# A change to a kernel

A Trainium2 kernel in raw Bass. Each change is traced through the code before it is run; then its result is given, and at the end why.

## The inputs

From the reference program:

~~~python
D_MODEL = 1024
BATCH = 1
SEQ = 256
DEPTH = 2
GRID_W = 64
CTX_LEN = 256
NORM_EPS = 1e-6
ROPE_THETA = 10000.0
Q_BLOCK = 128
GDN_HEADS = 8
GDN_DK = 64
GDN_DV = 64
GDN_CONV = 5
GDN_CHUNK = 64
GDN_QK_W = GDN_HEADS * GDN_DK
GDN_V_W = GDN_HEADS * GDN_DV
MLA_HEADS = 8
MLA_NOPE = 64
MLA_ROPE = 32
MLA_V = 64
MLA_Q_LORA = 256
MLA_KV_LORA = 128
NA_HEADS = 8
NA_DIM = 64
NA_WIN_H = 8
NA_WIN_W = 16
NA_W = NA_HEADS * NA_DIM
GQA_HEADS = 8
GQA_KV_HEADS = 2
GQA_DIM = 64
D_FF = -(-(8 * D_MODEL) // (3 * 256)) * 256
EVEN_SPLITS = (2 * GDN_QK_W + GDN_V_W, GDN_V_W, 2 * GDN_HEADS, 2 * GDN_HEADS, MLA_Q_LORA, MLA_KV_LORA, MLA_ROPE)
ODD_SPLITS = (NA_W, NA_W, NA_W, GQA_HEADS * GQA_DIM, GQA_KV_HEADS * GQA_DIM, GQA_KV_HEADS * GQA_DIM)
IN_EVEN = sum(EVEN_SPLITS)
IN_ODD = sum(ODD_SPLITS)
MIX_EVEN = GDN_V_W + MLA_HEADS * MLA_V
MIX_ODD = NA_W + GQA_HEADS * GQA_DIM
N_EVEN = (DEPTH + 1) // 2
N_ODD = DEPTH // 2
HEAD_DIM = 64
ATTN_WIDTH = D_MODEL // 2
KV_HEADS = 2
def setup_inputs(seed=0):
    out = dict(first_inputs(seed))
    for name, value in second_inputs(seed + 1).items():
        if name != "x":
            out[name + "_2"] = value
    return out
def setup_inputs(seed=0):
    import zlib
    import numpy as np
    out = dict(_drawn_inputs(seed))
    spreads = {}
    factors = {'mla_q_norm': 4.703,
     'mla_kv_norm': 2.98,
     'na_rpb': 12.351,
     'gqa_q_norm': 4.458,
     'gqa_k_norm': 4.477,
     'conv_ln_b_2': 4.665,
     'gdn_out_norm': 2.921}
    for name, (base, spread) in spreads.items():
        noise = np.random.default_rng([zlib.crc32(name.encode()), seed]).standard_normal(out[name].shape)
        drawn = base * np.exp(spread * noise) if base else spread * noise
        out[name] = jnp.asarray(drawn.astype(out[name].dtype))
    for name, factor in factors.items():
        out[name] = (out[name] * factor).astype(out[name].dtype)
    return out
~~~

## The kernel

This version passes the check below. Parts that the changes do not touch are left out, as marked.

~~~python
from contextlib import ExitStack
from dataclasses import dataclass
import concourse.bass as bass
from concourse import mybir
import numpy as np
F32 = mybir.dt.float32
I32 = mybir.dt.int32
ALU = mybir.AluOpType
ACT = mybir.ActivationFunctionType
AX = mybir.AxisListType.X
P = 128
D = 1024
KT = D // P
S = 256
T2 = 2 * S
GRID = 64
FF = 2816
# ... lines 18 to 23 left out
CB = 16
# ... lines 25 to 28 left out
SPARSE_ATTENTION = 7168
def columns(width, start=0):
    return [list(range(start + P * i, start + P * (i + 1))) for i in range(width // P)]
# ... lines 32 to 38 left out
def pack_tiles(w, tiles, rows=None):
    rows = np.arange(w.shape[0]) if rows is None else rows
    out = []
    for t in tiles:
        t = np.array(t)
        b = np.zeros((len(rows), P), np.float32)
        b[:, t >= 0] = w[rows][:, t[t >= 0]]
        out.append(b.reshape(-1, P, P))
    return np.concatenate(out)
def pack_rows(w, tiles):
    b = pack_tiles(w, tiles)
    n = len(tiles)
    return np.ascontiguousarray(b.reshape(n, -1, P, P).transpose(1, 0, 2, 3)).reshape(-1, P, P)
# ... lines 52 to 57 left out
def weight_blocks(x):
# ... lines 59 to 68 left out
    out.append(np.zeros((-sum(len(a) for a in out) % CB, P, P), np.float32))
    out.append(mods[5])
# ... lines 71 to 82 stand in the diff
        out.append((in_quarters, interleaved)[i](pack_tiles(x["w_ffn_gate"][i], columns(FF)), pack_tiles(x["w_ffn_up"][i], columns(FF)), KT))
        out.append(np.zeros((-sum(len(a) for a in out) % CB, P, P), np.float32))
# ... lines 85 to 175 left out
    at, out = 0, {}
# ... lines 177 to 205 left out
    def __init__(self, sem):
        self.sem, self.n = sem, 0
    def reserve(self, k):
        b = self.n
        self.n += k
        return b
def need(eng, deps):
    for sig, count in deps:
        if count > 0:
            eng.wait_ge(sig.sem, count)
class Plan:
    ENGINES = ("sync", "gpsimd", "scalar", "vector", "tensor")
    def __init__(self, nc, ctx, const_at, vector_at, n_blocks):
# ... lines 219 to 226 left out
        self.psum = ctx.enter_context(nc.psum_tensor("banks", [P, 8, 512], F32))
# ... lines 228 to 230 left out
        self.last_use = {}
        self.steps = {"vector": self.counter("vector_order"), "scalar": self.counter("scalar_order"), "gpsimd": self.counter("gpsimd_order")}
    def sbuf(self, name, n, dt=F32):
        return self.ctx.enter_context(self.nc.sbuf_tensor(name, [P, n], dt))[:, :]
    def counter(self, name):
        if name not in self.counters:
            self.counters[name] = Counter(self.ctx.enter_context(self.nc.semaphore(name)))
        return self.counters[name]
    def c(self, name):
        at, n = self.const_at[name]
        return self.const[:, at:at + n]
    def v(self, name):
        at, n = self.vector_at[name]
        return self.vec[:, at:at + n]
    def bank(self, n, width=512):
        return self.psum[:, n, 0:width]
    def next_blocks(self, n, done):
        first = self.taken
        self.taken += n
# ... lines 250 to 255 stand in the diff
        c = i // CB
        if c > self.seen_chunk:
            pe.wait_ge(self.chunk_arrived[c % RING].sem, 16 * (c // RING + 1))
            self.seen_chunk = c
    def add(self, **programs):
        self.programs.append(programs)
# ... lines 262 to 269 left out
def matmul_stage(K, n_m, n_k, rhs, T, evac, deps, who=None, k_ready=None, rows=None, banks=(0, 1, 2, 3), squares=False):
    who = who or (lambda m: "scalar")
    made, out = K.counter("products"), {e: K.counter(f"taken_out_by_{e}") for e in ("scalar", "vector")}
    b = made.reserve(n_m)
    after = []
# ... lines 275 to 277 left out
    first = [K.next_blocks(n_k, (made, b + m + 1)) for m in range(n_m)]
# ... lines 279 to 317 left out
    K.add(tensor=tensor, scalar=taker("scalar"), vector=sum_squares if squares else taker("vector"))
# ... lines 319 to 324 left out
def token_stage(K, n_k, width, lhs, n_t, evac, deps, banks=(0, 1, 2, 3)):
    made, out = K.counter("products"), K.counter("taken_out_by_scalar")
    b, e = made.reserve(1), out.reserve(n_t)
    n = -(-width // P)
    first = K.next_blocks(n_k * n, (made, b + 1))
    def tensor(pe):
        need(pe, deps)
        for k in range(n_k):
            K.arrived(pe, first + k * n)
            for t in range(n_t):
                mm = pe.matmul(K.bank(banks[t], width), lhs(k, t), K.block(first + k * n, n)[:, 0:width], start=(k == 0), stop=(k == n_k - 1))
        mm.then_inc(made.sem, 1)
    def scalar(act):
        act.wait_ge(made.sem, b + 1)
        for t in range(n_t):
            evac(act, t, K.bank(banks[t], width)).then_inc(out.sem, 1)
    K.add(tensor=tensor, scalar=scalar)
    return [(out, e + n_t)]
def scale_stage(K, groups, T, lhs, scale, apply, deps, eps="eps", n_apply=None, src_ready=None, sums=None):
# ... lines 344 to 352 left out
        for g, tiles in enumerate(groups):
# ... lines 354 to 370 left out
        for g, tiles in enumerate(groups):
# ... lines 372 to 384 left out
    K.add(scalar=scalar, tensor=tensor, vector=vector)
    return applied, ap, [(applied, ap + (n_apply or len(groups)))]
def token_norm(K, sums, T, apply, deps):
# ... lines 388 to 390 left out
    total, root, inverse = K.psum[:, 4, 0:nt], K.token_root[:, 0:nt], K.token_inverse[:, 0:nt]
    def scalar(act):
        act.wait_ge(summed.sem, su + 1)
        act.activation(root, total, ACT.Sqrt, bias=K.c("eps"), scale=1.0 / D).then_inc(rooted.sem, 1)
    def tensor(pe):
        need(pe, deps)
        for t in range(nt):
            mm = pe.matmul(total[:, t:t + 1], sums[:, t * P:t * P + P], K.c("ones")[:, 0:1], start=True, stop=True)
        mm.then_inc(summed.sem, 1)
        pe.wait_ge(inverted.sem, iv + 1)
        for t in range(nt):
            mm = pe.matmul(K.bank(5)[:, t * P:t * P + P], inverse[:, t:t + 1].to_broadcast([P, P]), K.c("ident"), start=True, stop=True)
        mm.then_inc(spread.sem, 1)
    def vector(dve):
        dve.wait_ge(rooted.sem, ro + 1)
        dve.reciprocal(inverse, root).then_inc(inverted.sem, 1)
        dve.wait_ge(spread.sem, sp + 1)
        apply(dve, 0, K.bank(5, T), lambda ins: ins.then_inc(applied.sem, 1))
    K.add(scalar=scalar, tensor=tensor, vector=vector)
# ... lines 410 to 416 stand in the diff
    def apply(dve, g, r, emit):
        for k in range(KT):
            for hf in halves:
                o = hf * S - lo
# ... lines 421 to 426 stand in the diff
        for k in range(KT):
            act.wait_ge(applied.sem, ap + k + 1)
            for hf in halves:
                o = hf * S - lo
                ins = act.activation(out[:, k, o:o + S], out[:, k, o:o + S], ACT.Identity, bias=shift(k, hf))
            ins.then_inc(shifted.sem, 1)
    K.add(scalar=scalar)
    return (lambda k: [(shifted, b + k + 1)]), [(shifted, b + KT)]
def residual(K, h, T, lo, y, gain, deps):
# ... lines 436 to 448 left out
    applied, ap, ready = token_norm(K, K.sums[:, 0:T], T, apply, deps)
    return ready, lambda k: [(applied, ap + k + 1)]
class Modulation:
    def __init__(self, K, layer, n, silu, mod, product_bank, turned_bank, row=None):
        self.K, self.layer, self.n, self.silu, self.mod = K, layer, n, silu, mod
        self.banks = product_bank, turned_bank
        self.sig = [K.counter(x) for x in ("mod_product", "mod_kept", "mod_turned", "mod_added")]
        self.at = [x.reserve(1 if i else KT) for i, x in enumerate(self.sig)]
        self.first = [K.next_blocks(16, (self.sig[0], self.at[0] + k + 1)) for k in range(KT)]
        self.row = K.root[:, self.at[1] % 2, :] if row is None else row
    def after(self, i):
        return [(self.sig[i], self.at[i] + (1 if i else KT))]
    def product(self, pe, lo=0, hi=KT):
# ... lines 462 to 479 left out
    def add(self, dve):
        need(dve, self.after(2))
        bias = self.K.v("b_mod").rearrange("p (l n j m) -> p l n j m", l=2, n=3, j=4)[:, self.layer, self.n]
        two = self.K.bank(self.banks[1]).rearrange("p (m j c x) -> p j m c x", m=4, j=4, c=2)[:, :, :, :, 0]
        out = self.mod[:, self.layer, 16 * self.n:16 * self.n + 16, :].rearrange("p (j m) c -> p j m c", j=4)
        dve.tensor_tensor(out=out, in0=two, in1=bc(bias, 3, 2), op=ALU.add).then_inc(self.sig[3].sem, 1)
def first_norm(K, h, piece, gains, gain, shift, out, tokens_ready, rest_of_constants):
    counts = {"squared": KT, "summed": 1, "rooted": 1, "row_inverses": 1, "n_unit": KT, "n_gains": 1, "n_by_scalar": KT // 2, "n_by_vector": KT // 2}
    sg = {n: K.counter(n) for n in counts}
    at = {n: sg[n].reserve(c) for n, c in counts.items()}
    r = K.inverse[:, 0, :]
    halves = lambda k: [(out[:, k, hf * S:hf * S + S], gain(k, hf), shift(k, hf)) for hf in range(2)]
    def tensor(pe):
        piece.product(pe, 0, 4)
        for k in range(KT):
            pe.wait_ge(sg["squared"].sem, at["squared"] + k + 1)
            mm = pe.matmul(K.bank(5), K.c("ones"), out[:, k, :], start=(k == 0), stop=(k == KT - 1))
        mm.then_inc(sg["summed"].sem, 1)
        piece.product(pe, 4, KT)
        piece.turn(pe)
# ... lines 500 to 504 left out
        act.activation(r, K.bank(5), ACT.Sqrt, bias=K.c("eps"), scale=1.0 / D).then_inc(sg["rooted"].sem, 1)
# ... lines 506 to 528 left out
    K.add(tensor=tensor, scalar=scalar, vector=vector)
# ... lines 530 to 536 left out
    K.add(vector=vector)
# ... lines 538 to 546 left out
def attention_stage(K, rounds, outs, deps, buf, beside=None):
# ... lines 548 to 550 left out
    sg = {x: K.counter(x) for x in names}
    at = {x: sg[x].reserve(c) for x, c in names.items()}
# ... lines 553 to 556 left out
    maximum, total, inverse = small[:, 0:4], small[:, 4:8], small[:, 8:12]
# ... lines 558 to 561 left out
        nk = rounds[r].n // P
        eng.wait_ge(sg["turned"].sem, at["turned"] + i + 1)
        if r >= 2:
            eng.wait_ge(sg["weighed"].sem, at["weighed"] + r - 1)
        o, ps = probT[:, i % 4, 0:nk, :], K.bank(4 + j, rounds[r].n).rearrange("p (k n) -> p k n", k=nk)
        ins = eng.tensor_copy(o, ps) if by[i] else eng.activation(o, ps, ACT.Copy)
# ... lines 568 to 592 left out
                mm.then_inc(sg["turned"].sem, 1)
# ... lines 594 to 625 left out
                act.wait_ge(sg["turned"].sem, at["turned"] + i - 3)
# ... lines 627 to 640 left out
    def vector(dve):
        for r in range(len(rounds) + 2):
# ... lines 643 to 656 left out
            if r >= 5 and (r - 2) % 4 == 3:
# ... lines 658 to 661 left out
                ps, iv = (a.rearrange("p (a n) -> p a n", a=o.shape[1]) for a in (K.bank(6), spread))
                dve.tensor_tensor(out=o, in0=ps, in1=iv, op=ALU.mult).then_inc(sg["group_out"].sem, 1)
    K.add(tensor=tensor, scalar=scalar, vector=vector)
    return [(sg["group_out"], at["group_out"] + len(outs))]
def rope_stage(K, items, rot, T, deps, tmp):
    turned, done = K.counter("rotated"), K.counter("roped")
    n = len(items)
    b, e = turned.reserve(n), done.reserve(n)
    def tensor(pe):
        need(pe, deps)
        for i, (x, lo, hi, *_) in enumerate(items):
            if i >= 2:
                pe.wait_ge(done.sem, e + i - 1)
            pe.matmul(K.psum[lo:hi, 4 + i % 2, 0:T], rot[lo:hi, lo:hi], x, start=True, stop=True).then_inc(turned.sem, 1)
    def vector(dve):
        step = K.in_turn(dve, "vector")
        need(dve, deps)
        for i, (x, lo, hi, cos, sin, out) in enumerate(items):
            dve.wait_ge(turned.sem, b + i + 1)
# ... lines 681 to 683 left out
            ins.then_inc(done.sem, 1)
            if i < n - 1:
                dve.wait_ge(done.sem, e + i + 1)
    K.add(tensor=tensor, vector=vector)
    return [(done, e + n)]
class TokenProjection:
# ... lines 690 to 702 stand in the diff
        self.at = {c: self.sg[c].reserve(x) for c, x in counts.items()}
        self.begin = K.taken
# ... lines 705 to 711 left out
    def hit(self, name, i):
        return (self.sg[name], self.at[name] + i)
# ... lines 714 to 717 left out
    def add_weights(self, dve, p, name="vector"):
        K, sg = self.K, self.sg
# ... lines 720 to 733 left out
        lo, hi = self.groups[g]
# ... lines 735 to 745 left out
        K, n = self.K, self.n
# ... lines 747 to 760 left out
        return pe.matmul(self.bank[i], left, b, start=(p == 0), stop=(p == n - 1))
    def pairs(self, pe, lo, hi, banks_free=None):
# ... lines 763 to 772 left out
            mm.then_inc(self.sg["f_products"].sem, 1)
# ... lines 774 to 778 left out
            self.product(pe, n - 1, i).then_inc(self.sg["f_products"].sem, 1)
    def turn(self, pe, tiles):
        scaled = {2: ("taken_out_by_vector", 1), 3: ("taken_out_by_vector", 2), 0: ("taken_out_by_vector", 3), 1: ("taken_out_by_scalar", 1)}
        for half in (1, 0):
            for k in tiles:
# ... lines 784 to 786 left out
                if not half:
                    mm.then_inc(self.sg["turned"].sem, 1)
    def norm(self, act):
        sg, y = self.sg, self.y
        sums, partial, root, inverse = self.K.token_sum, self.K.token_partial, self.K.token_root[:, 0:2], self.K.token_inverse[:, 0:2]
        need(act, [self.final(1)])
        act.activation(y[:, 0], self.bank[1], ACT.Copy).then_inc(sg["f_first"].sem, 1)
        for j, q in enumerate((0, 3, 2, 1)):
# ... lines 795 to 797 left out
            act.activation(self.junk[:, j % 2], y[:, q], ACT.Square, accum_out=sums[:, q:q + 1]).then_inc(sg["squared"].sem, 1)
            if j >= 2:
                half = 3 - j
                need(act, [self.hit("summed", 1)])
                need(act, [self.hit("squared", j + 1)])
                act.activation(root[:, half:half + 1], sums[:, q:q + 1], ACT.Sqrt, bias=partial[:, half:half + 1], scale=1.0 / D).then_inc(sg["rooted"].sem, 1)
        need(act, [self.hit("row_inverses", 2)])
# ... lines 805 to 811 stand in the diff
        need(dve, [self.final(6)])
        step(add(1, 0, 6))
        add(0, 0, 2).then_inc(sg["f_quarters"].sem, 1)
# ... lines 815 to 818 left out
        add(3, 2, 5).then_inc(sg["f_quarters"].sem, 1)
        need(dve, [self.final(4)])
        add(2, 2, 4).then_inc(sg["f_quarters"].sem, 1)
        need(dve, [self.hit("squared", 2)])
# ... lines 823 to 828 stand in the diff
            dve.reciprocal(iv, root[:, half:half + 1]).then_inc(sg["row_inverses"].sem, 1)
            need(dve, [self.hit("row_inverses", 2 - half)])
            for q in (2, 3) if half else (0,):
                dve.tensor_scalar(y[:, q], y[:, q], iv, None, ALU.mult).then_inc(sg["taken_out_by_vector"].sem, 1)
    def residual(self, dve, h, gain, tiles):
        lo = self.half * S
        for k in tiles:
            need(dve, [self.hit("turned", k // 2 * 2 + 2)])
            x = h[:, k, lo:lo + S]
            dve.scalar_tensor_tensor(out=x, in0=self.tile(k), scalar=gain(k, self.half), in1=x, op0=ALU.mult, op1=ALU.add).then_inc(self.sg["applied"].sem, 1)
    def run(self, h, gain, banks_free):
        self.reserve_tail()
        def tensor(pe):
            self.pairs(pe, 0, self.n - 2, {3: banks_free})
            self.last(pe)
            self.turn(pe, range(KT))
        def vector(dve):
# ... lines 846 to 851 stand in the diff
        return self.done()
    def done(self):
# ... lines 854 to 859 stand in the diff
        self.K, self.wide, self.u = K, wide, R.u.rearrange("p (k n) -> p k n", k=KT)
        z = quarters.rearrange("p i n -> p (i n)")
        m = Area(R.m)
        first, second = ([m.get(4, P) for _ in range(3)] for _ in range(2))
        rest = Area(R.u)
        later = [[rest.get(hi - lo, P) for _ in range(3)] for lo, hi in self.GROUPS[1:]]
        third = [m.get(4, P), m.get(4, P), z[:, 0:512].rearrange("p (i n) -> p i n", n=P)]
# ... lines 867 to 880 stand in the diff
        sg = {c: K.counter(c) for c in counts}
        at = {c: sg[c].reserve(x) for c, x in counts.items()}
        b.reserve_tail()
        hit = lambda name, i: (sg[name], at[name] + i)
# ... lines 885 to 891 stand in the diff
                if i:
                    need(pe, [a.hit("applied", 2 * i)])
                a.turn(pe, range(2 * i, 2 * i + 2))
                b.pairs(pe, 2 + i, 3 + i)
            for k in range(KT):
                need(pe, [hit("squared", k + 1)])
                mm = pe.matmul(K.bank(3, S), K.c("ones"), self.squares[:, k], start=(k == 0), stop=(k == KT - 1))
# ... lines 899 to 904 stand in the diff
            need(act, [a.hit("applied", KT)])
            for k in range(KT):
                act.activation(self.squares[:, k], h[:, k, 0:S], ACT.Square).then_inc(sg["squared"].sem, 1)
            need(act, [hit("summed", 1)])
            act.activation(root, K.bank(3, S), ACT.Sqrt, bias=K.c("eps"), scale=1.0 / D).then_inc(sg["rooted"].sem, 1)
            for k in range(KT):
                need(act, [hit("applied", k + 1)])
                act.activation(u[:, k, 0:S], u[:, k, 0:S], ACT.Identity, bias=next_shift(k, 0)).then_inc(sg["shifted"].sem, 1)
            b.norm(act)
        def vector(dve):
# ... lines 915 to 920 left out
                if p in (4, 6, 8):
                    b.add_tokens(dve, p // 2 - 2)
# ... lines 923 to 931 stand in the diff
            for k in range(KT):
                dve.scalar_tensor_tensor(out=u[:, k, 0:S], in0=h[:, k, 0:S], scalar=next_gain(k, 0), in1=inverse, op0=ALU.mult, op1=ALU.mult).then_inc(sg["applied"].sem, 1)
# ... lines 934 to 939 stand in the diff
def feed_forward(K, u, T, n_f, hidden, tmp, deps, k_ready, parts):
    made, gated, mixed = K.counter("pairs"), K.counter("gated"), K.counter("hidden")
    b, g, h = made.reserve(2 * n_f), gated.reserve(n_f), mixed.reserve(n_f)
    first = []
    for f in range(n_f):
        first += [K.next_blocks(KT, (made, b + 2 * f + 1)), K.next_blocks(KT, (made, b + 2 * f + 2))]
    def tensor(pe):
        need(pe, deps)
        for i in range(2 * n_f):
            if i >= 4:
                pe.wait_ge(mixed.sem, h + i // 2 - 1)
            for k in range(KT):
                if i == 0:
                    need(pe, k_ready(k))
                K.arrived(pe, first[i] + k)
                mm = pe.matmul(K.bank(i % 4, T), K.block(first[i] + k), u[:, k, 0:T], start=(k == 0), stop=(k == KT - 1))
            mm.then_inc(made.sem, 1)
    def scalar(act):
        for f in range(n_f):
            act.wait_ge(made.sem, b + 2 * f + 1)
            if f >= 2:
                act.wait_ge(mixed.sem, h + f - 1)
            act.activation(tmp[:, f % 2, 0:T], K.bank(2 * f % 4, T), ACT.Silu).then_inc(gated.sem, 1)
    groups = [(lo, min(lo + 4, n_f // 2)) for lo in range(0, n_f // 2, 4)]
    sums, weight_sums, y = parts
    down = TokenProjection(K, hidden, n_f, by_group(sums, groups), weight_sums, y, lambda k: [(mixed, h + k + 1)], groups)
# ... lines 966 to 975 left out
    K.add(tensor=tensor, scalar=scalar, vector=vector)
    return down, [(mixed, h + n_f)]
class WideFeedForward:
    H = KT // 2
    def __init__(self, K, u, n_f, hidden, token_sums, sums, quarters, first_out):
        self.K, self.u, self.n = K, u, n_f
        self.hidden, self.t, self.s, self.z, self.p1 = hidden, token_sums, sums, quarters, first_out
        counts = {"f_weights": n_f, "f_tokens": 4, "f_products": n_f, "f_first": n_f, "f_quarters": n_f, "f_gate": n_f // 2, "f_hidden": n_f // 2}
        self.sg = {c: K.counter(c) for c in counts}
        self.at = {c: self.sg[c].reserve(x) for c, x in counts.items()}
        self.begin = K.taken
        assert self.begin % CB == 0
        for p in range(n_f):
            K.next_blocks(CB, (self.sg["f_products"], self.at["f_products"] + p + 1))
# ... lines 990 to 995 left out
        K, sg, at = self.K, self.sg, self.at
# ... lines 997 to 999 left out
            dve.wait_ge(sg["f_products"].sem, at["f_products"] + p - 1)
# ... lines 1001 to 1007 left out
    def hit(self, name, i):
        return (self.sg[name], self.at[name] + i)
    def ready(self, k):
        return [self.hit("f_hidden", k // 2 + 1)]
    def run(self, deps, k_ready, second_half, meanwhile, down):
        K, sg, at, H, u, n = self.K, self.sg, self.at, self.H, self.u, self.n
# ... lines 1014 to 1028 left out
                    pe.wait_ge(sg["f_quarters"].sem, at["f_quarters"] + p - 1)
# ... lines 1030 to 1044 left out
            product(0, 4).then_inc(sg["f_products"].sem, 1)
# ... lines 1046 to 1049 left out
            product(1, 4).then_inc(sg["f_products"].sem, 1)
# ... lines 1051 to 1053 left out
                product(p, 3).then_inc(sg["f_products"].sem, 1)
        def scalar(act):
            for p in range(n):
                act.wait_ge(sg["f_products"].sem, at["f_products"] + p + 1)
                if p:
                    act.wait_ge(sg["f_quarters"].sem, at["f_quarters"] + p)
                act.activation(self.p1, self.outs(p)[1], ACT.Copy).then_inc(sg["f_first"].sem, 1)
                if p % 2 == 0:
                    act.wait_ge(sg["f_quarters"].sem, at["f_quarters"] + p + 1)
# ... lines 1063 to 1068 stand in the diff
            dve.wait_ge(sg["f_tokens"].sem, at["f_tokens"] + 2)
            dve.tensor_tensor(out=t2, in0=u[:, H:, S:], in1=t1, op=ALU.subtract).then_inc(sg["f_tokens"].sem, 1)
# ... lines 1071 to 1074 left out
            for p in range(n):
                o = self.outs(p)
                dve.wait_ge(sg["f_first"].sem, at["f_first"] + p + 1)
# ... lines 1078 to 1084 left out
                dve.tensor_tensor(out=z[:, 1:3], in0=z[:, 1:6:4], in1=o["3,4"], op=ALU.add).then_inc(sg["f_quarters"].sem, 1)
                if p % 2:
                    dve.wait_ge(sg["f_quarters"].sem, at["f_quarters"] + p + 1)
# ... lines 1088 to 1091 left out
                else:
                    down.a.add_weights(dve, p + 2 - n)
# ... lines 1094 to 1100 stand in the diff
    def get(self, *shape):
        n = int(np.prod(shape))
        for r in self.regions:
            if r[1] + n <= r[0].shape[-1]:
                ap = r[0][:, r[1]:r[1] + n]
                r[1] += n
                if len(shape) == 1:
                    return ap
                names = "abcd"[:len(shape)]
                return ap.rearrange(f"p ({' '.join(names)}) -> p {' '.join(names)}", **{x: y for x, y in zip(names, shape)})
        raise ValueError(f"no room for {shape}: {[(r[0].shape, r[1]) for r in self.regions]}")
# ... lines 1112 to 1119 left out
    sg = {n: K.counter(n) for n in per}
    at = {n: sg[n].reserve(c * NP) for n, c in per.items()}
# ... lines 1122 to 1437 left out
    K.add(tensor=tensor, scalar=scalar, vector=vector, gpsimd=gpsimd)
    return [(sg[n], at[n] + per[n] * NP) for n in ("g_o_out", "g_uw_out")] + fills[-1].after(3)
def even_projections(K, R, u, k_ready, qkvT, gate, qd, kvd, kpe, ktok, vtok, pads, conv, narrow, low_squares):
    G = R.gate
# ... lines 1442 to 1444 left out
    NF = 19
# ... lines 1446 to 1448 left out
    sg = {n: K.counter(n) for n in counts}
    at = {n: sg[n].reserve(c) for n, c in counts.items()}
    gates_first = K.next_blocks(KT, (sg["e_gates"], at["e_gates"] + 1))
    first = [K.next_blocks(KT, (sg["e_product"], at["e_product"] + f + 1)) for f in range(NF)]
    ab = K.bank(7, 384).rearrange("p (t n) -> p t n", t=4)
    sums = K.bank(7, 256)
# ... lines 1455 to 1564 left out
        act.activation(lg, lg, ACT.Exp, scale=-1.0).then_inc(sg["e_small"].sem, 1)
# ... lines 1566 to 1669 left out
    K.add(tensor=tensor, scalar=scalar, vector=vector, gpsimd=gpsimd)
# ... lines 1671 to 1680 left out
    ready = [(sg[n], at[n] + counts[n]) for n in ("e_last", "e_factors", "e_key", "e_unit", "e_turn_out")]
    return ready, [(sg["e_low"], at["e_low"] + 2)], last
def output_norm(K, O, gate, deps):
    squared, summed, rooted, done = (K.counter(n) for n in ("o_square", "o_sum", "o_root", "o_gated"))
# ... lines 1685 to 1688 left out
    def tensor(pe):
        for i in range(4):
            pe.wait_ge(squared.sem, sq + i + 1)
            pe.matmul(K.bank(4 + i), K.c("halves"), squares[i], start=True, stop=True).then_inc(summed.sem, 1)
    def scalar(act):
        need(act, deps)
        for i in range(4):
            act.activation(squares[i], O[:, i, :], ACT.Square).then_inc(squared.sem, 1)
        for i in range(4):
            act.wait_ge(summed.sem, su + i + 1)
            act.activation(roots[i], K.bank(4 + i), ACT.Sqrt, bias=K.c("eps"), scale=1.0 / 64).then_inc(rooted.sem, 1)
# ... lines 1700 to 1708 left out
    K.add(tensor=tensor, scalar=scalar)
    return [(done, dn + 16)], [(rooted, ro + 4)], beside
def even_mixer(K, R, u, k_ready, mod_pieces):
    T = T2
    area = Area(R.arena)
# ... lines 1714 to 1718 left out
    G = R.gate
    ya = Area(R.y)
    B = {"ktok": ya.get(4, 512), "vtok": ya.get(4, 512)}
    projected, low_ready, last_gate = even_projections(K, R, u, k_ready, qkvT, gate, qd, kvd, kpe, B["ktok"], B["vtok"], pads, conv,
                                                       R.extra[:, 0:P].rearrange("p (t n) -> p t n", t=4), R.extra[:, 512:1024])
    early = Area(R.arena[:, 10240:], R.m[:, 2048:], K.square.rearrange("p i n -> p (i n)"), K.inverse.rearrange("p i n -> p (i n)"))
# ... lines 1725 to 1746 left out
    K.add(gpsimd=clear_states)
    ready = projected + [(zero, z + 1)]
    pairs = (((0, 0), (1, 1)), ((0, 1), (1, 0)), ((0, 2), (1, 3)), ((0, 3), (1, 2)))
    ready = delta_stage(K, B, G, pairs, [mod_pieces.pop(0)(6, 7) for _ in pairs], last_gate, ready)
# ... lines 1751 to 1756 left out
    values = ma.get(4, 512)
    buf = attention_buffers(K, ma)
    tmp = ma.get(2, 2, S)
    ready = latent_up(K, qd, kvd, kpe, q, k, values, tmp, ready + low_ready, rooted, normalise)
# ... lines 1761 to 1767 left out
    ready = attention_stage(K, rounds, outs, ready, buf, lambda dve, r: normalise(dve, r + 8))
# ... lines 1769 to 1771 left out
    sg = {n: K.counter(n) for n in counts}
    at = {n: sg[n].reserve(c) for n, c in counts.items()}
# ... lines 1774 to 1844 left out
    K.add(tensor=tensor, scalar=scalar, vector=vector, gpsimd=gpsimd)
    return [(sg["l_taken"], at["l_taken"] + 16), (sg["l_roped"], at["l_roped"] + 4), (spread, sp + 16)]
def attention_buffers(K, area):
    return area.get(4, 512), area.get(4, 4, P), K.small, area.get(512)
def head_squares(K, gq, gk, deps):
    made = K.counter("h_squares")
    b = made.reserve(2)
    def scalar(act):
        need(act, deps)
        act.activation(K.square.rearrange("p i n -> p (i n)"), gq.rearrange("p i n -> p (i n)"), ACT.Square).then_inc(made.sem, 1)
        act.activation(K.inverse[:, 1], gk[:, 0], ACT.Square).then_inc(made.sem, 1)
    K.add(scalar=scalar)
    return [(made, b + 2)]
def head_norms(K, gq, gk, scaled_gain, tmp, squares_made):
    counts = {"h_sums": 1, "h_roots": 1, "h_normed": 2, "h_turned": 1, "h_roped": 1}
    sg = {n: K.counter(n) for n in counts}
    at = {n: sg[n].reserve(c) for n, c in counts.items()}
# ... lines 1862 to 1869 left out
    def scalar(act):
        act.wait_ge(sg["h_sums"].sem, at["h_sums"] + 1)
        act.activation(flat, K.psum[:, 4:6, :].rearrange("p i n -> p (i n)"), ACT.Sqrt, bias=K.c("eps"), scale=1.0 / 64)
        act.activation(K.inverse[:, 0], K.bank(6), ACT.Sqrt, bias=K.c("eps"), scale=1.0 / 64).then_inc(sg["h_roots"].sem, 1)
# ... lines 1874 to 1878 left out
    def vector(dve):
# ... lines 1880 to 1886 left out
        dve.scalar_tensor_tensor(out=gk[:, 0], in0=gk[:, 0], scalar=K.v("gqa_k_norm"), in1=K.inverse[:, 0], op0=ALU.mult, op1=ALU.mult).then_inc(sg["h_normed"].sem, 1)
# ... lines 1888 to 1893 left out
        dve.tensor_tensor(out=tmp[:, 0, 0:S], in0=K.bank(6, S), in1=sin, op=ALU.mult)
        step(dve.tensor_tensor(out=tmp[:, 1, 0:S], in0=gk[:, 0, lat], in1=cos, op=ALU.mult))
# ... lines 1896 to 1910 stand in the diff
    turns, roped = head_norms(K, gq, gk, scaled_gain, tmp, squares_made)
    table_ready = bias_window(K, R, table_loaded)
    r = matmul_stage(K, 4, KT, lambda k: u[:, k, :], T2, lambda e, m, ps: e.activation(nk[:, m, :], ps, ACT.Copy), r)
# ... lines 1914 to 1920 stand in the diff
                    v=lambda j, kt, i=i: nv[:, kt, 64 * (2 * i + j):64 * (2 * i + j) + 64], n=T2,
# ... lines 1922 to 1937 left out
def bias_window(K, R, deps):
    done = K.counter("bias_ready")
# ... lines 1940 to 1966 left out
    def scalar(act):
        act.wait_ge(a.sem, ab + 1)
        K.in_turn(act, "scalar")(act.activation(quarter, ang, ACT.Abs))
        act.activation(R.dsa_sin, ang, ACT.Sin)
        act.activation(R.dsa_cos, quarter, ACT.Sin, bias=K.c("half_pi"), scale=-1.0).then_inc(b.sem, 1)
# ... lines 1972 to 2259 left out
class Regions:
    pass
def program(nc, weights, const, vectors, x, p_in, rows, rpb, positions, out, const_at, vector_at, n_blocks):
    with ExitStack() as ctx:
# ... lines 2264 to 2326 left out
        def gain(layer, s):
            return lambda k, hf: gains[:, layer, s, k, hf:hf + 1]
        def shift(layer, part):
            return lambda k, hf: mod[:, layer, 8 * part + k, hf:hf + 1]
        kr = first_norm(K, h, Modulation(K, 0, 0, silu, mod, 4, 6), gain_products(0, (0,)), gain(0, 0), shift(0, 0), u, have, rest_of_constants)
# ... lines 2332 to 2340 left out
        wide_hidden, quarters, s0 = fa.get(22, T2), fa.get(6, S), [fa.get(4 * P) for _ in range(4)]
        s1, first_out = [fa.get(4 * P) for _ in range(4)], fa.get(S)
# ... lines 2343 to 2349 stand in the diff
                fa = Area(*regions)
                self.weight_sums, self.token_sums = [[fa.get(512) for _ in range(4)] for _ in range(2)], [fa.get(4, P) for _ in range(3)]
                self.token_sums = by_group(self.token_sums, groups)
                self.mix, self.groups, self.n_early, self.last = mix, groups, n_early, []
            def ahead(self, ready):
# ... lines 2355 to 2365 left out
            def run(self, gain, r):
# ... lines 2367 to 2377 left out
                return to.run(h, gain, r)
        token_y = R.y[:, 0:4 * 512].rearrange("p (q n) -> p q n", q=4)
# ... lines 2380 to 2392 stand in the diff
                K.add(tensor=lambda pe: last_piece.product(pe, 6, 8), scalar=last_piece.keep)
# ... lines 2394 to 2398 left out
            if layer == 0:
                down = WideDown(K, R, wide, wide_hidden, FF // P, (s0, s1), quarters)
# ... lines 2401 to 2407 stand in the diff
                hidden, tmp = fa.get(22, T), fa.get(2, T)
                parts = [fa.get(11, P) for _ in range(3)], [[fa.get(512) for _ in range(4)] for _ in range(2)], token_y
                down, r = feed_forward(K, u, T, FF // P, hidden, tmp, [], kr, parts)
                root_table(K)
                r, tiles = down.run(h, gain(layer, 3), r)
# ... lines 2413 to 2424 left out
        for layer in range(2):
            def plain(name, layer=layer):
                return lambda k, hf: K.v(name)[:, 8 * layer + k:8 * layer + k + 1]
            kr, _ = modulated_norm(K, h, S, S, plain("norm_mix_pre"), None, u2, [], tiles)
            wo = OutProjection(R.mix2, [(0, 2), (2, 4)], 2, (R.arena[:, SPARSE_ATTENTION:],))
            r = sparse_mixer(K, R, layer, u2, r, kr, wo.ahead)
            r, tiles = wo.run(plain("norm_mix_post"), r)
            kr, _ = modulated_norm(K, h, S, S, plain("norm_mlp_pre"), None, u2, [], tiles)
# ... lines 2433 to 2527 left out
~~~

## The check

Each version is built for the chip and then run in the instruction-level simulator with its race detector on. The run must end, and the outputs must be finite and agree with the reference within bounds. A version can fail by a data race, a semaphore race, a deadlock, NaN or inf, wrong values, a read of memory that it has not written, or a refusal by the build. The simulator fills memory that was never written with NaN and refuses most reads of bytes that still belong to an earlier tile.

## Change 1, to the kernel above

~~~diff
--- before.py
+++ after.py
@@ -71,12 +71,12 @@
     for i in range(2):
         if i == 1:
             w = x["w_in_odd"][0]
+            out.append(pack_tiles(w, columns(128, 2048)))
+            out.append(pack_rows(w, columns(128, 2176)))
             out.append(pack_tiles(w, paired(1536)))
-            out.append(pack_tiles(w, columns(128, 2048)))
             out.append(pack_tiles(w, columns(512)))
             out.append(pack_tiles(w, columns(512, 512)))
             out.append(pack_rows(w, columns(512, 1024)))
-            out.append(pack_rows(w, columns(128, 2176)))
             rows = np.concatenate([np.arange(512)] + [np.array(t) for t in paired(512)])
             out.append(np.zeros((-sum(len(a) for a in out) % CB, P, P), np.float32))
             out.append(pack_rows(x["w_out_odd"][0][rows], columns(D)))
@@ -250,6 +250,8 @@
         for c in range(first // CB, self.taken // CB + 1):
             self.last_use[c] = done
         return first
+    def hold(self, i, done):
+        self.last_use[i // CB] = done
     def block(self, i, n=1):
         return self.ring[:, i // CB % RING, i % CB * P:(i % CB + n) * P]
     def arrived(self, pe, i):
@@ -410,7 +412,7 @@
     return applied, ap, [(applied, ap + KT)]
 def root_table(K):
     K.add(scalar=lambda act: act.activation(K.spare, K.c("eps"), ACT.Sqrt))
-def modulated_norm(K, h, T, lo, gain, shift, out, deps, src_ready=None):
+def modulated_norm(K, h, T, lo, gain, shift, out, deps, src_ready=None, beside=None):
     shifted = K.counter("shifted")
     b = shifted.reserve(KT)
     halves = range(lo // S, 2) if T == T2 or lo else range(2)
@@ -421,6 +423,8 @@
                 ins = dve.scalar_tensor_tensor(out=out[:, k, o:o + S], in0=h[:, k, hf * S:hf * S + S], scalar=gain(k, hf), in1=r[:, o:o + S], op0=ALU.mult, op1=ALU.mult)
             emit(ins)
     applied, ap, ready = scale_stage(K, [[h[:, k, lo:lo + T] for k in range(KT)]], T, K.c("ones"), 1.0 / D, apply, deps, n_apply=KT, src_ready=src_ready)
+    if beside:
+        K.add(**beside)
     if shift is None:
         return (lambda k: [(applied, ap + k + 1)]), ready
     def scalar(act):
@@ -690,13 +694,13 @@
     BANK = {1: 4, 2: 5, 3: 6, 4: 7, 5: 0, 6: 1, 7: 2}
     TURNED = (5, 6, 7, 3)
     LAST = (1, 2, 6, 7, 5, 4, 3)
-    def __init__(self, K, x, n_k, token_sums, weight_sums, y, k_ready, groups, ahead=1, half=1, turned=(5, 6, 7, 3), junk=None, sets_free=()):
+    def __init__(self, K, x, n_k, token_sums, weight_sums, y, k_ready, groups, ahead=1, half=1, turned=(5, 6, 7, 3), junk=None, sets_free=(), banks=None):
         self.K, self.n, self.k_ready, self.groups = K, n_k // 2, k_ready, groups
         self.t, self.s, self.y, self.ahead, self.half, self.turned, self.sets_free = weight_sums, token_sums, y, ahead, half, turned, sets_free
         self.junk = K.square if junk is None else junk
         a = x.rearrange("p (i j) (c n) -> p i j c n", j=2, c=2)
         self.a11, self.a12, self.a21, self.a22 = (a[:, :, j, c] for c in range(2) for j in range(2))
-        self.bank = {i: K.bank(b) for i, b in self.BANK.items()}
+        self.bank = {i: K.bank(b) for i, b in (banks or self.BANK).items()}
         n = self.n
         counts = {"f_weights": n, "f_tokens": len(groups), "f_products": n + 5, "f_first": 1, "f_quarters": 4}
         self.sg = {c: K.counter(c) for c in counts}
@@ -805,7 +809,7 @@
         act.activation(y[:, 1], y[:, 1], ACT.Copy, scale=inverse[:, 0:1]).then_inc(sg["taken_out_by_scalar"].sem, 1)
     def combine(self, dve):
         sg, y, bank = self.sg, self.y, self.bank
-        sums, partial, root, inverse = self.K.token_sum, self.K.token_partial, self.K.token_root[:, 0:2], self.K.token_inverse[:, 0:2]
+        sums, partial = self.K.token_sum, self.K.token_partial
         step = self.K.in_turn(dve, "vector")
         add = lambda q, x, i: dve.tensor_tensor(out=y[:, q], in0=y[:, x], in1=bank[i], op=ALU.add)
         need(dve, [self.hit("f_first", 1)])
@@ -823,6 +827,9 @@
         dve.tensor_scalar(partial, sums[:, 0:4:3], 1.0 / D, EPS, ALU.mult, ALU.add).then_inc(sg["summed"].sem, 1)
         need(dve, [self.final(3)])
         add(1, 1, 3).then_inc(sg["f_quarters"].sem, 1)
+    def scale(self, dve):
+        sg, y = self.sg, self.y
+        root, inverse = self.K.token_root[:, 0:2], self.K.token_inverse[:, 0:2]
         for half in (1, 0):
             iv = inverse[:, half:half + 1]
             need(dve, [self.hit("rooted", 2 - half)])
@@ -846,6 +853,7 @@
             for p in range(2, self.n):
                 self.add_weights(dve, p)
             self.combine(dve)
+            self.scale(dve)
             self.residual(dve, h, gain, range(KT))
         K = self.K
         K.add(tensor=tensor, scalar=self.norm, vector=vector)
@@ -854,6 +862,66 @@
         return [self.hit("applied", KT)], lambda k: [self.hit("applied", k + 1)]
 def by_group(sums, groups):
     return [tuple(a[:, lo:hi] for a in sums) for lo, hi in groups]
+class ContextKeys:
+    def __init__(self, K, u, gk, gv):
+        self.K, self.u, self.gk, self.gv = K, u, gk, gv
+        self.made = K.counter("products")
+        self.at = self.made.reserve(2)
+        self.first = K.next_blocks(2 * KT, (self.made, self.at + 2))
+    def keys(self, pe, lo, bank):
+        for k in range(KT):
+            self.K.arrived(pe, self.first + k)
+            mm = pe.matmul(bank[:, 0:S], self.K.block(self.first + k), self.u[:, k, lo:lo + S], start=(k == 0), stop=(k == KT - 1))
+        return mm
+    def values(self, pe, tokens, banks):
+        for t, b in zip(tokens, banks):
+            for k in range(KT):
+                self.K.arrived(pe, self.first + KT + k)
+                mm = pe.matmul(self.K.bank(b, P), self.u[:, k, t * P:t * P + P], self.K.block(self.first + KT + k), start=(k == 0), stop=(k == KT - 1))
+        return mm
+    def early_keys(self, ready):
+        def tensor(pe):
+            need(pe, ready(KT - 1))
+            self.keys(pe, 0, self.K.bank(0)).then_inc(self.made.sem, 1)
+        return tensor
+    def early_values(self, pe):
+        self.values(pe, range(2), (1, 2)).then_inc(self.made.sem, 1)
+    def take_early(self, act):
+        out = self.out
+        act.wait_ge(self.made.sem, self.at + 1)
+        act.activation(self.gk[:, 0, 0:S], self.K.bank(0, S), ACT.Copy).then_inc(out.sem, 1)
+        act.wait_ge(self.made.sem, self.at + 2)
+        for t in range(2):
+            ins = act.activation(self.gv[:, t], self.K.bank(1 + t, P), ACT.Copy)
+        ins.then_inc(out.sem, 1)
+    def reserve_taken(self):
+        self.out = self.K.counter("taken_out_by_scalar")
+        self.out_at = self.out.reserve(2)
+        return [(self.out, self.out_at + 2)]
+    def late_keys(self):
+        K = self.K
+        made, out = K.counter("products"), K.counter("taken_out_by_scalar")
+        m, o = made.reserve(1), out.reserve(1)
+        def scalar(act):
+            act.wait_ge(made.sem, m + 1)
+            act.activation(self.gk[:, 0, S:], K.bank(7, S), ACT.Copy).then_inc(out.sem, 1)
+        K.add(tensor=lambda pe: self.keys(pe, S, K.bank(7)).then_inc(made.sem, 1), scalar=scalar)
+        return [(out, o + 1)]
+    def late_values(self, banks_free):
+        K = self.K
+        made, out = K.counter("products"), K.counter("taken_out_by_scalar")
+        m, o = made.reserve(1), out.reserve(1)
+        K.hold(self.first, (made, m + 1))
+        def tensor(pe):
+            need(pe, banks_free)
+            self.values(pe, range(2, 4), (0, 1)).then_inc(made.sem, 1)
+        def scalar(act):
+            act.wait_ge(made.sem, m + 1)
+            for t in range(2):
+                ins = act.activation(self.gv[:, 2 + t], K.bank(t, P), ACT.Copy)
+            ins.then_inc(out.sem, 1)
+        K.add(tensor=tensor, scalar=scalar)
+        return [(out, o + 1)]
 class WideDown:
     GROUPS = [(0, 4), (4, 8), (8, 11)]
     def __init__(self, K, R, wide, hidden, n_k, weight_sums, quarters):
@@ -867,14 +935,14 @@
         fourth = [x[:, 0:3] for x in first]
         self.wide_done = [wide.hit("f_products", wide.n)]
         ready = lambda k: wide.ready(k)
-        common = dict(weight_sums=weight_sums, k_ready=ready, groups=self.GROUPS, junk=z[:, 512:1536].rearrange("p (i n) -> p i n", i=2))
+        common = dict(banks={1: 0, 2: 1, 3: 2, 4: 4, 5: 5, 6: 6, 7: 7}, weight_sums=weight_sums, k_ready=ready, groups=self.GROUPS, junk=z[:, 512:1536].rearrange("p (i n) -> p i n", i=2))
         ys = [R.y[:, 2048 * i:2048 * i + 2048].rearrange("p (q n) -> p q n", q=4) for i in range(2)]
         self.a = TokenProjection(K, hidden[:, :, 0:S], n_k, [first] + later, y=ys[0], half=0, turned=(3, 3, 3, 3),
                                  sets_free=[wide.hit("f_products", wide.n - 1), wide.hit("f_products", wide.n)], **common)
         free = self.a.final(4)
         self.b = TokenProjection(K, hidden[:, :, S:], n_k, [second, third, fourth], y=ys[1], half=1, ahead=3, sets_free=[free, free], **common)
         self.squares = R.y[:, 0:2048].rearrange("p (k n) -> p k n", k=KT)
-    def run(self, h, gain, next_gain, next_shift, banks_free):
+    def run(self, h, gain, next_gain, next_shift, banks_free, keys):
         K, a, b, u, n = self.K, self.a, self.b, self.u, self.a.n
         a.reserve_tail()
         counts = {"squared": KT, "summed": 1, "rooted": 1, "applied": KT, "shifted": KT}
@@ -885,7 +953,7 @@
         root, inverse = K.root[:, 0, 0:S], K.inverse[:, 0, 0:S]
         banks = {1: [a.hit("f_first", 1)], 2: [a.hit("f_quarters", 1)], 3: [a.hit("f_quarters", 4)]}
         def tensor(pe):
-            a.pairs(pe, 0, n - 2, {1: banks_free})
+            a.pairs(pe, 0, n - 2, {1: banks_free[0], 4: banks_free[1]})
             a.last(pe)
             b.pairs(pe, 0, 2, banks)
             for i in range(4):
@@ -899,6 +967,7 @@
             mm.then_inc(sg["summed"].sem, 1)
             b.pairs(pe, 6, n - 2)
             b.last(pe)
+            keys.early_keys(lambda k: [hit("shifted", k + 1)])(pe)
             b.turn(pe, range(KT))
         def scalar(act):
             a.norm(act)
@@ -923,9 +992,10 @@
             a.combine(dve)
             b.add_weights(dve, 0)
             b.add_weights(dve, 1)
+            a.scale(dve)
             for i in range(4):
+                b.add_weights(dve, 2 + i)
                 a.residual(dve, h, gain, range(2 * i, 2 * i + 2))
-                b.add_weights(dve, 2 + i)
             b.add_weights(dve, 6)
             need(dve, [hit("rooted", 1)])
             step(dve.reciprocal(inverse, root))
@@ -934,6 +1004,7 @@
             for p in range(7, n):
                 b.add_weights(dve, p)
             b.combine(dve)
+            b.scale(dve)
             b.residual(dve, h, gain, range(KT))
         K.add(tensor=tensor, scalar=scalar, vector=vector)
         return (lambda k: [hit("shifted", k + 1)]), *b.done()
@@ -1063,6 +1134,7 @@
                     act.activation(self.hidden[:, p:p + 2, :].rearrange("p f n -> p (f n)"), z[:, 0:4].rearrange("p i n -> p (i n)"), ACT.Silu).then_inc(sg["f_gate"].sem, 1)
         def vector(dve):
             step = K.in_turn(dve, "vector")
+            self.add_weights(dve, 0)
             need(dve, k_ready(KT - 1))
             dve.tensor_tensor(out=t3, in0=u[:, H:, S:], in1=u[:, 0:H, S:], op=ALU.subtract).then_inc(sg["f_tokens"].sem, 1)
             dve.tensor_tensor(out=t1, in0=u[:, 0:H, S:], in1=u[:, 0:H, 0:S], op=ALU.subtract).then_inc(sg["f_tokens"].sem, 1)
@@ -1094,7 +1166,7 @@
                 if p == 9:
                     down.a.add_tokens(dve, 0)
         K.add(tensor=tensor, scalar=scalar, vector=vector)
-        return [self.hit("f_quarters", n)]
+        return [self.hit("f_quarters", n - 1)], [self.hit("f_quarters", n)]
 class Area:
     def __init__(self, *regions):
         self.regions = [[r, 0] for r in regions]
@@ -1896,15 +1968,18 @@
         dve.tensor_tensor(out=gk[:, 0, lat], in0=tmp[:, 0, 0:S], in1=tmp[:, 1, 0:S], op=ALU.add).then_inc(sg["h_roped"].sem, 1)
     K.add(tensor=sums, scalar=scalar, vector=vector)
     return turns, [(sg["h_roped"], at["h_roped"] + 1)]
-def odd_mixer(K, R, u, deps, k_ready, table_loaded, ahead):
-    area = Area(R.arena, R.y)
-    nq, gq, nk, gk = area.get(4, S), area.get(4, S), area.get(4, T2), area.get(1, T2)
-    nv, gv = area.get(4, 512), area.get(4, P)
-    buf = attention_buffers(K, area)
-    tmp = area.get(2, T2)
+def odd_buffers(K, R):
+    area, b = Area(R.arena[:, 0:10820], R.y), Regions()
+    b.nq, b.gq, b.nk, b.gk = area.get(4, S), area.get(4, S), area.get(4, T2), area.get(1, T2)
+    b.nv, b.gv = area.get(4, 512), area.get(4, P)
+    b.attention = attention_buffers(K, area)
+    b.tmp = area.get(2, T2)
+    return b
+def odd_mixer(K, R, B, keys, u, deps, k_ready, table_loaded, ahead):
+    nq, gq, nk, gk, nv, gv, buf, tmp = B.nq, B.gq, B.nk, B.gk, B.nv, B.gv, B.attention, B.tmp
     lat = slice(S, T2)
     r = matmul_stage(K, 4, KT, lambda k: u[:, k, lat], S, lambda e, m, ps: e.activation(gq[:, m, :], ps, ACT.Copy), deps, k_ready=k_ready)
-    rk = matmul_stage(K, 1, KT, lambda k: u[:, k, :], T2, lambda e, m, ps: e.activation(gk[:, 0, :], ps, ACT.Copy), [], banks=(7,))
+    rk = keys.late_keys()
     squares_made = head_squares(K, gq, gk, rk)
     r = matmul_stage(K, 4, KT, lambda k: u[:, k, lat], S, lambda e, m, ps: e.activation(nq[:, m, :], ps, ACT.Copy, scale=0.125), r)
     scaled_gain = K.small[:, 12:13]
@@ -1914,7 +1989,7 @@
     K.add(tensor=turns)
     tokens = lambda k, t: u[:, k, t * P:t * P + P]
     r = token_stage(K, KT, 512, tokens, 4, lambda e, t, ps: e.activation(nv[:, t], ps, ACT.Copy), r)
-    r = token_stage(K, KT, P, tokens, 4, lambda e, t, ps: e.activation(gv[:, t], ps, ACT.Copy), r) + roped
+    r = keys.late_values(r) + roped
     table = R.table
     part = lambda j: slice(64 * j, 64 * j + 64)
     rounds = [Round(q=lambda j, i=i, t=t: nq[part(j), i, t * P:t * P + P], k=lambda j, i=i: nk[part(j), i, :],
@@ -2343,7 +2418,6 @@
         token_sums = [y[:, 2 * i:2 * i + 2, :].rearrange("p k n -> p (k n)").rearrange("p (k n) -> p k n", k=4) for i in range(4)]
         wide = WideFeedForward(K, u, FF // P, wide_hidden, token_sums, (s0, s1), quarters, first_out)
         r, tiles = residual(K, h, T2, 0, y, gain(0, 1), r)
-        K.add(vector=lambda dve: wide.add_weights(dve, 0))
         K.add(tensor=lambda pe: last_piece.product(pe, 1, 6))
         class OutProjection:
             def __init__(self, mix, groups, n_early, regions):
@@ -2380,13 +2454,11 @@
         for layer in range(2):
             T, lo = (T2, 0) if layer == 0 else (S, S)
             if layer == 1:
-                kr, _ = modulated_norm(K, h, S, S, gain(1, 0), shift(1, 0), u[:, :, S:], [], tiles)
-                full = R.arena
-                R.arena = full[:, 0:10820]
-                R.mixed = full[:, 10820:10820 + KT * S].rearrange("p (k n) -> p k n", k=KT)
+                early = keys.reserve_taken()
+                kr, _ = modulated_norm(K, h, S, S, gain(1, 0), shift(1, 0), u[:, :, S:], [], tiles, beside={"tensor": keys.early_values, "scalar": keys.take_early})
+                R.mixed = R.arena[:, 10820:10820 + KT * S].rearrange("p (k n) -> p k n", k=KT)
                 wo = OutProjection(R.mixed, [(0, 3), (3, 4)], 3, (R.u, R.y[:, 2048:]))
-                r = odd_mixer(K, R, u, r, kr, table_loaded, wo.ahead)
-                R.arena = full
+                r = odd_mixer(K, R, odd, keys, u, r + early, kr, table_loaded, wo.ahead)
                 r, tiles = wo.run(gain(1, 1), r)
             kr, _ = modulated_norm(K, h, T, lo, gain(layer, 2), shift(layer, 3), u, [], tiles)
             if layer == 0:
@@ -2401,7 +2473,9 @@
                 r = wide.run([], kr, last_piece.after(1), {"tensor": last_piece.turn, "vector": last_piece.add, "done": last_piece.after(3)}, down)
                 gain_stage(K, last_piece.after(3), gain_products(1, (0, 1, 2, 3)))
                 root_table(K)
-                first_ready, r, tiles = down.run(h, gain(0, 3), gain(1, 0), shift(1, 0), r)
+                odd = odd_buffers(K, R)
+                keys = ContextKeys(K, u, odd.gk, odd.gv)
+                _, r, tiles = down.run(h, gain(0, 3), gain(1, 0), shift(1, 0), r, keys)
                 table_loaded = bias_load(K, R, rpb, r)
             else:
                 fa = Area(R.arena)
~~~

### Trace

**Step 1. The hunks in order.**
- Packing: layer 1's `columns(128, 2048)` (8 blocks) and `columns(128, 2176)` (8 blocks) move to the front of `w_in_odd`.
- `hold`: rewrites `last_use` of one ring chunk.
- `modulated_norm(beside=)`: inserts programs between the scale stage and the shifts.
- `TokenProjection`: a `banks` argument, and `combine` is split into `combine` and `scale`; `run` calls both.
- `ContextKeys`: counters `products` and `taken_out_by_scalar`; banks 0, 1, 2, 7, then 0, 1; buffers `gk`, `gv`.
- `WideDown`: map {1:0, 2:1, 3:2, 4:4, 5:5, 6:6, 7:7}; split `banks_free`; `early_keys` between `b.last` and `b.turn`; vector order changed.
- `WideFeedForward`: `add_weights(dve, 0)` moves inside `run`; two ready lists are returned.
- `odd_buffers`, `odd_mixer`: the same areas, allocated earlier; key and value stages replaced.
- `program`: reserves, passes and waits accordingly.

**Step 2. Do packing and taking still agree?** `ContextKeys` takes `2 * KT` = 16 blocks: 0..7 for keys, 8..15 for values. It is built after `WideDown` and before any `odd_mixer` stage. The packed order is then gq 32, nq 32, nk 32, nv 32, which is the stage order. `pack_rows` of one tile gives 8 blocks indexed by k, and `values` reads `first + KT + k`. The value matmul takes a [128, 128] block as moving operand into `bank(b, P)`, which is legal. Order and shapes agree.

**Step 3. Does the held chunk survive?** If `first` is a multiple of 16, the pair fills one chunk c. gq takes c+1 and c+2, nq c+3 and c+4, nk c+5 and c+6, nv c+7 and c+8. `K.hold(self.first, (made, m + 1))` keeps chunk c until `late_values`, which the PE runs after nv. Chunk c+8 must therefore have a slot besides c, so `RING` must be at least 9. The value of `RING` and the loader are left out. This stays a possible deadlock that the printed lines neither show nor exclude.

**Step 4. Buffers.** With first fit in `R.arena[:, 0:10820]`: nq 0..1024, gq to 2048, nk to 4096, gk to 4608, nv to 6656, gv to 7168, the first attention buffer to 9216. The next 2048 would end at 11264, so it goes to `R.y`; 512 ends at 9728 and tmp at 10752. `take_early` writes gk and gv. It is queued on ScalarE after the norm's own scalar program, whose source tiles are `b`'s `applied` signals, and its wait `at + 2` needs `early_values`, which is behind `b.turn`. The hidden activations are consumed before that. `gq` waits on `r + early`. No overlap is found.

**Step 5. Counters.** `products`: +1 from `early_keys`, +2 from `early_values`, both on the PE, reserved before gq's four. `taken_out_by_scalar`: `reserve_taken` follows `down.run`, so the increments of `a.norm` and `b.norm` have lower numbers, and ScalarE issues them in that order. `late_keys` reserves after gq and executes after gq. The numbering matches.

**Step 6. The vector order in `WideDown`.** Could `b.add_weights(2 + i)` before `a.residual` close a cycle? For i=0 the sets come free through `b.pairs(0, 2)`, which needs only `a`'s `f_quarters`, given by `a.combine`, already executed. For i=2, `add_weights(4)` needs product p=2 if two sets rotate; the PE makes it in trip 0 after `a.turn(0..1)`, which waits on `a.scale`, also earlier on VectorE. For i=3, product p=3 needs `a.hit("applied", 2)`, made by the residual of trip 0. No cycle appears under that reading; the wait inside `add_weights` is left out.

**Step 7. The new bank map for `a`, then `b`.** `a` waits `f_quarters` n-1 at product 1 and n at product 4. That suits banks 0..2 last used by p=20 and banks 4..7 by p=21, though `outs` is left out. `a.turn` and the squares sum use bank 3, which no product uses now. `b`'s first products wait {1: `f_first` 1, 2: `f_quarters` 1, 3: `f_quarters` 4} of `a`. So bank 0 is explicitly protected by the ScalarE copy that empties it.

**Step 8. Is bank 0 protected again when `early_keys` writes it?** The PE queue is `b.last(pe)`, then `keys.early_keys(...)`, then `b.turn`. `early_keys` does `need(pe, ready(KT - 1))`, which is `hit("shifted", KT)`, then writes `K.bank(0)[:, 0:S]` with `start=True`. Under the new map `b.bank[1]` is bank 0. It is emptied in `b.norm`: `need(act, [self.final(1)])`, then `act.activation(y[:, 0], self.bank[1], ACT.Copy).then_inc(sg["f_first"].sem, 1)`.

ScalarE's order is `shifted` 1..8 first, then `b.norm(act)`. The shifted wait therefore lies before the copy and says nothing about it. `final(1)` orders the PE's product 1 before the copy, the opposite direction. The waits on `b`'s `f_first` are in `combine` on VectorE. The PE's next printed dependence on `b`'s tail would be in `turn`, through `scaled`, and that comes after the keys.

**Step 9. Can another edge close it?** `K.arrived` waits for a DMA, whose slot is freed by a `last_use` signal. For chunks of `b` that is an `f_products` count, which the PE makes. `b`'s last `f_weights` comes from VectorE before `b.combine`, so before it waits on `f_first`. The body of `last` is partly left out, but the printed products of `b.last` go to seven distinct banks and need no `f_first`. By `LAST`, product 1 ends first and six others follow, so the copy would usually finish in time; elapsed time is not an order. ScalarE reading bank 0 and the PE writing it stay unordered. The Trainium skill's PSUM page says that a TensorE write and a ScalarE read of one bank and quadrant at once raise a collision, and that such accesses must be guarded by semaphore.

**Step 10. The remaining places.** `early_values` writes banks 1 and 2 after `b.turn`, whose waits on `taken_out_by_vector` follow all of `b.combine`; closed. The later ScalarE read of bank 0 in `take_early` is covered by `early` before gq writes it. `late_keys` uses bank 7 before `head_squares` reads gk. `late_values` waits on nv's take-out before banks 0 and 1. The moved `wide.add_weights(dve, 0)` is behind `residual` and the norm on VectorE, and no printed wait before it needs it.

**Step 11. Weighing.** The forecast is a data race on PSUM bank 0: the keys' first matmul against `b.norm`'s copy of `bank[1]`, with no semaphore between them on any printed line. A ring deadlock is possible only if `RING` is below 9. The chance of passing rests on an unseen wait in `last`.

Verdict before the run: it fails with a data race (chance of passing: 15 in 100).

### Result

The version failed with a data race.

~~~text
PsumBankConflict: PSUM bank conflict (core 0): PE WRITE(banks) and the earlier Activation READ(banks) both use PSUM bank 0, partitions 0-31, and nothing orders them: the earlier instruction is Activation instruction #362 and engine PE is only synchronized with Activation instructions through #361.
Prior Instruction I-1638 : ACT Activation wait:S[f_products]>=48 out=[dt.float32@branch_set+2048:[[4096, 128], [1, 512]]] in=[dt.float32@banks_set:[[4096, 128], [1, 512]], 0, 1, 0] func=ActivationFunctionType.Copy  update:S[f_first]++1
Current Instruction I-11990 :  PE Matmult wait:S[chunk_arrived_3]>=352 out=[dt.float32@banks_set:[[4096, 128], [1, 256]]] in=[dt.float32@normed_set:[[4096, 128], [1, 256]], dt.float32@weight_ring_set+6144:[[10240, 128], [1, 128]]] start_tensor_calc=True stop_tensor_calc=False tile_size=(128, 128) tile_position=(0, 0) 
~~~

## Trying a fix

Step 8 found it: Activation #362, with `f_products` >= 48 and `f_first`++1, is the bank-0 read of `b.norm`; the PE matmul is the keys' first. The weight address settles step 3 too: row 10240 over 2048 makes `RING` 5, so `late_values` must precede `nk`.

~~~diff
--- before.py
+++ after.py
@@ -968,4 +968,5 @@
             b.pairs(pe, 6, n - 2)
             b.last(pe)
+            need(pe, [b.hit("f_first", 1)])
             keys.early_keys(lambda k: [hit("shifted", k + 1)])(pe)
             b.turn(pe, range(KT))
@@ -1981,4 +1982,5 @@
     r = matmul_stage(K, 4, KT, lambda k: u[:, k, lat], S, lambda e, m, ps: e.activation(gq[:, m, :], ps, ACT.Copy), deps, k_ready=k_ready)
     rk = keys.late_keys()
+    r = keys.late_values(r)
     squares_made = head_squares(K, gq, gk, rk)
     r = matmul_stage(K, 4, KT, lambda k: u[:, k, lat], S, lambda e, m, ps: e.activation(nq[:, m, :], ps, ACT.Copy, scale=0.125), r)
@@ -1989,6 +1991,5 @@
     K.add(tensor=turns)
     tokens = lambda k, t: u[:, k, t * P:t * P + P]
-    r = token_stage(K, KT, 512, tokens, 4, lambda e, t, ps: e.activation(nv[:, t], ps, ACT.Copy), r)
-    r = keys.late_values(r) + roped
+    r = token_stage(K, KT, 512, tokens, 4, lambda e, t, ps: e.activation(nv[:, t], ps, ACT.Copy), r) + roped
     table = R.table
     part = lambda j: slice(64 * j, 64 * j + 64)
~~~

The PE now waits for the copy out of bank 0, which needs product 1 of `b` and the `shifted` work ahead of it on ScalarE, for which the keys wait anyway, so no cycle arises. Chunk c is released after gq and before `nk` asks for c+5, and counters are still reserved in queue order. `nq` waits for the values' take-out of banks 0 and 1. The risk left is in unprinted lines: bank use of the norm's scale stage, or another fault behind this one. Chance of passing: 80 in 100.

The patched version passed the check.

The run confirms that the patched version is clean in the simulator; it was not run on a chip. The wait on `b`'s `f_first` cures the race. The moved `late_values` was not tested alone, and "must precede `nk`" leans on the left-out loader. What is given up is overlap: the early keys wait for the copy, and nq for the values' take-out. The wait could also stand inside `early_keys`.

## Why change 1 failed

The deciding rule is on the Trainium skill's PSUM page: a TensorE write and a ScalarE access of one bank and quadrant must be separated by a semaphore. Before the change, product 1 was in bank 4 and no keys were made inside `b`'s tail; the first layer-1 matmul stage came after `b`'s residual. An overlap would harm a chip too.

The second fault, inferred and not run, has its own rule: a ring chunk may be held only while fewer chunks than the ring has slots are taken after it. nq ends at chunk c+4, and nk begins at c+5, which shares c's slot.

The trace in hindsight. The forecast was right. Step 8 decided it: the eight `shifted` increments precede the copy, and nothing later reaches the PE before the keys.

Step 9's open doubt, a wait hidden in `last`, is settled by the message: the PE knows Activation only through #361. Step 3's doubt rested on the left-out `RING`. The message's ring row gives 5 slots, below the 9 required, and its offset 6144 is the start of slot 3, so the pair is aligned. A deadlock therefore likely stood behind the race, though no run showed it. The patched version runs `late_values` before nq and does not have it. Steps 6, 7 and 9 also leaned on left-out bodies of `add_weights`, `outs` and `last`. Step 6 was wrong that `b.pairs(0, 2)` needs only `a`'s `f_quarters`: the `banks` map also makes it wait for `a`'s `f_first`. That wait closes no cycle, because `a.combine`, which is earlier on VectorE, has already waited for it.

To carry over. When a change puts a matmul into a PSUM bank just emptied by another engine, check that some wait orders the PE's write after the emptying copy. The copy's own increment will do, and so will one ordered after the copy; one issued before the copy will not. When it also holds a ring chunk for a later use, count the chunks taken in between against the ring's slots.
